# A change to a kernel

A Trainium2 kernel in Tile. Each change is traced through the code before it is run; then its result is given, and at the end why.

## The inputs

From the reference program:

~~~python
D_MODEL = 2048
BATCH = 1
SEQ = 256
DEPTH = 1
LRU_WIDTH = D_MODEL // 2
LRU_HEADS = 8
LRU_BLOCK = LRU_WIDTH // LRU_HEADS
LRU_CONV = 4
LRU_C = 8.0
N_HEADS = 8
N_KV_HEADS = 2
GQA = N_HEADS // N_KV_HEADS
HEAD_DIM = (D_MODEL - LRU_WIDTH) // N_HEADS
ATTN_WIDTH = N_HEADS * HEAD_DIM
KV_WIDTH = N_KV_HEADS * HEAD_DIM
MIX_WIDTH = LRU_WIDTH + ATTN_WIDTH
N_BRANCH = 3
CMP_BLOCK = 32
CMP_STRIDE = 16
SEL_BLOCK = 64
N_SEL = 16
N_LOCAL_SEL = 2
WINDOW = 512
Q_BLOCK = 128
IN_WIDTH = 2 * LRU_WIDTH + ATTN_WIDTH + 6 * KV_WIDTH + N_BRANCH * N_HEADS
D_FF = 3 * D_MODEL
FFN_CONV = 3
EPS = 1e-6
NEG_INF = -1e30
FORCE_SCORE = 1e4
kernel_name = 'hymba_rglru_nsa_convffn_block'
~~~

The reference program's inputs, by name, type and shape:

~~~text
x: float32 [1, 256, 2048]
g_mix: float32 [1, 2048]
w_in: float32 [1, 2048, 4632]
lru_conv_w: float32 [1, 4, 1024]
lru_conv_b: float32 [1, 1024]
lru_wa: float32 [1, 8, 128, 128]
lru_ba: float32 [1, 1024]
lru_wx: float32 [1, 8, 128, 128]
lru_bx: float32 [1, 1024]
lru_lambda: float32 [1, 1024]
cmp_pe_k: float32 [1, 32, 128]
cmp_w1_k: float32 [1, 4096, 128]
cmp_b1_k: float32 [1, 128]
cmp_w2_k: float32 [1, 128, 128]
cmp_pe_v: float32 [1, 32, 128]
cmp_w1_v: float32 [1, 4096, 128]
cmp_b1_v: float32 [1, 128]
cmp_w2_v: float32 [1, 128, 128]
g_lru_out: float32 [1, 1024]
g_attn_out: float32 [1, 1024]
w_out: float32 [1, 2048, 2048]
g_ffn: float32 [1, 2048]
w_up: float32 [1, 2048, 12288]
ffn_conv_w: float32 [1, 3, 6144]
ffn_conv_b: float32 [1, 6144]
w_down: float32 [1, 6144, 2048]
g_final: float32 [2048]
~~~

## The kernel

This version passes the check below.

~~~python
from collections import deque
from contextlib import ExitStack
import concourse.bass as bass
import concourse.tile as tile
from concourse import mybir
from concourse._compat import with_exitstack
from concourse.masks import make_causal_mask, make_identity
F32 = mybir.dt.float32
F32R = mybir.dt.float32r
AF = mybir.ActivationFunctionType
OP = mybir.AluOpType
AX = mybir.AxisListType
P = 128
S = 256
NB = S // P
D = 2048
KT = D // P
LRU = 1024
HEADS = 8
KVH = 2
GQA = HEADS // KVH
FF = 3 * D
NC = 15
CB = 32
CS = 16
EPS = 1e-6
NEG = -1e30
QSCALE = 128 ** -0.5
LOAD = 2048
PART = 1024
LOOK_LOAD = 5
LOOK_SPLIT = 2
FF_CUT = 3
TILE_NS = 655
TAIL = 8
C_X, C_G, C_Q, C_KC, C_VC, C_KS, C_VS, C_KW, C_VW, C_BG = (
    0, 1024, 2048, 3072, 3328, 3584, 3840, 4096, 4352, 4608)
class Part:
    def __init__(self, load, k0, nk, cols, mm, post):
        self.load, self.k0, self.nk, self.cols = load, k0, nk, cols
        self.mm, self.post, self.pre = mm, post, None
        self.hi = self.lo = None
class Lane:
    def __init__(self):
        self.tasks, self.due = deque(), 0
    def add(self, task):
        self.tasks.append(task)
    def run(self, now):
        while self.tasks and self.due <= now:
            try:
                self.due = max(self.due, now - TILE_NS) + next(self.tasks[0])
            except StopIteration:
                self.tasks.popleft()
    def drain(self):
        for t in self.tasks:
            for _ in t:
                pass
        self.tasks.clear()
@with_exitstack
def hymba_block(ctx, tc, x, g_mix, w_in, lru_conv_w, lru_conv_b, lru_wa, lru_ba, lru_wx, lru_bx, lru_lambda,
                cmp_pe_k, cmp_w1_k, cmp_b1_k, cmp_w2_k, cmp_pe_v, cmp_w1_v, cmp_b1_v, cmp_w2_v,
                g_lru_out, g_attn_out, w_out, g_ffn, w_up, ffn_conv_w, ffn_conv_b, w_down, g_final, out):
    nc = tc.nc
    PSUM = bass.MemoryType.PSUM
    pool = lambda name, bufs=1, **kw: ctx.enter_context(tc.tile_pool(name=name, bufs=bufs, **kw))
    cst = pool("cst")
    resp = pool("res")
    acts = pool("acts", 2 * KT // 4)
    rawp = pool("raw", 3)
    hip = pool("hi", 4)
    lop = pool("lo", 4)
    sm = pool("sm", 2)
    ev = pool("ev", 1)
    ps_mm = pool("ps_mm", 2, space=PSUM)
    ps_s = pool("ps_s", 2, space=PSUM)
    ps_t = pool("ps_t", 2, space=PSUM)
    mm = nc.tensor.matmul
    tt = nc.vector.tensor_tensor
    stt = nc.vector.scalar_tensor_tensor
    ts = nc.vector.tensor_scalar
    act = nc.scalar.activation
    ident = cst.tile([P, P], F32, name="ident")
    make_identity(nc, ident)
    xr = resp.tile([P, NB, D], F32, name="xr")
    x3 = x[0].rearrange("(b p) c -> p b c", p=P)
    def load_x(cg):
        nc.sync.dma_start(xr[:, :, cg * 512:(cg + 1) * 512], x3[:, :, cg * 512:(cg + 1) * 512])
    gm_row = cst.tile([KT, P], F32, name="gm_row")
    load_x(0)
    nc.scalar.dma_start(gm_row, g_mix[0].rearrange("(k p) -> k p", p=P))
    warm = rawp.tile([P, LOAD], F32, name="raw")[:, :256]
    nc.vector.memset(warm, 0.0)
    wps = ps_s.tile([P, 512], F32, name="s")
    for _ in range(6):
        mm(wps[:, :256], lhsT=warm[:, :P], rhs=warm, start=True, stop=True)
    mixctx, cmpctx = ExitStack(), ExitStack()
    mix = mixctx.enter_context(tc.tile_pool(name="mix", bufs=1))
    cmpp = cmpctx.enter_context(tc.tile_pool(name="cmpp", bufs=1))
    rows = cmpp.tile([98, P], F32, name="rows")
    frow = cmpp.tile([96, 2, P], F32, name="frow")
    perow = cmpp.tile([64, P], F32, name="perow")
    r128 = lambda v: v.rearrange("(k p) -> k p", p=P)
    def load_vectors():
        q = nc.gpsimd
        q.dma_start(perow[0:32], cmp_pe_k[0])
        q.dma_start(perow[32:64], cmp_pe_v[0])
        q.dma_start(rows[80:81], cmp_b1_k)
        q.dma_start(rows[81:82], cmp_b1_v)
        q.dma_start(rows[0:32], lru_conv_w[0].rearrange("t (k p) -> (t k) p", p=P))
        for r, v in ((32, lru_conv_b), (40, lru_ba), (48, lru_bx), (56, lru_lambda), (64, g_lru_out), (72, g_attn_out)):
            q.dma_start(rows[r:r + 8], r128(v[0]))
        q.dma_start(rows[82:98], r128(g_ffn[0]))
        q.dma_start(frow[:, 0], ffn_conv_w[0, 0:2].rearrange("t (k p) -> (t k) p", p=P))
        q.dma_start(frow[0:48, 1], r128(ffn_conv_w[0, 2]))
        q.dma_start(frow[48:96, 1], r128(ffn_conv_b[0]))
    load_vectors()
    ones = cst.tile([P, 1], F32, name="ones")
    nc.vector.memset(ones, 1.0)
    cmask = cst.tile([P, P], F32, name="cmask")
    make_causal_mask(nc, cmask, mask_val=NEG)
    cval = cst.tile([P, NB, NC], F32, name="cval")
    cneg = cst.tile([P, NB, NC], F32, name="cneg")
    nc.vector.memset(cval, 1.0)
    for b in range(NB):
        nc.gpsimd.affine_select(cval[:, b], cval[:, b], compare_op=OP.is_ge, fill=0.0, base=b * P - (CB - 1),
                                pattern=[[-CS, NC]], channel_multiplier=1)
    ts(cneg, cval, -1.0, -NEG, op0=OP.add, op1=OP.mult)
    gm = cst.tile([P, KT], F32, name="gm")
    vec = cst.tile([P, 98], F32, name="vec")
    fvec = cst.tile([P, 2, 96], F32, name="fvec")
    pe = cst.tile([P, 64], F32, name="pe")
    cols = lambda dst, src, n: (lambda t: (nc.tensor.transpose(t[:, :n], src, ident[:n, :n]),
                                           nc.vector.tensor_copy(dst, t[:, :n])))(ps_t.tile([P, 512], F32, name="pt"))
    cols(gm, gm_row, KT)
    conv_w = lambda tap, t: vec[:, tap * 8 + t:tap * 8 + t + 1]
    conv_b = lambda t: vec[:, 32 + t:33 + t]
    g_lru = lambda t: vec[:, 64 + t:65 + t]
    g_att = lambda t: vec[:, 72 + t:73 + t]
    g_ff = lambda t: vec[:, 82 + t:83 + t]
    f_w = lambda tap, t: fvec[:, tap // 2, (tap % 2) * 48 + t:(tap % 2) * 48 + t + 1]
    f_b = lambda t: fvec[:, 1, 48 + t:49 + t]
    def inv_sqrt(v, y):
        w = v.shape[-1]
        r = sm.tile([P, w], F32, name="rms_r")
        t = sm.tile([P, w], F32, name="rms_t")
        nc.vector.reciprocal(r, v)
        act(r, r, AF.Sqrt)
        if w == 1:
            stt(t, r, v, r, op0=OP.mult, op1=OP.mult)
        else:
            tt(t, r, r, op=OP.mult)
            tt(t, t, v, op=OP.mult)
        ts(t, t, -0.5, 1.5, op0=OP.mult, op1=OP.add)
        tt(y, r, t, op=OP.mult)
    def inv_rms(total, n, name):
        v = sm.tile(total.shape, F32, name="rms_v")
        y = cst.tile(total.shape, F32, name=name)
        ts(v, total, 1.0 / n, EPS, op0=OP.mult, op1=OP.add)
        inv_sqrt(v, y)
        return y
    def across(rs, name):
        t = ps_t.tile([P, 512], F32, name="pt")
        for b in range(NB):
            mm(t[:, b * P:(b + 1) * P], lhsT=rs[:, b:b + 1].to_broadcast([P, P]), rhs=ident, start=True, stop=True)
        r = cst.tile([P, S], F32, name=name)
        nc.vector.tensor_copy(r, t[:, :S])
        return r
    def over_pair(r):
        return r.unsqueeze(1).to_broadcast([P, 2, S])
    def split_new():
        return acts.tile([P, 4, 2, S], F32R, name="act")
    def scratch_new():
        return split_new().bitcast(F32)
    def two_parts(dst, src, gain=None):
        hi, lo = dst[:, 0], dst[:, 1]
        if gain is None:
            act(hi, src, AF.Copy)
            tt(lo, src, hi.bitcast(F32), op=OP.subtract)
        else:
            act(hi, src, AF.Copy, scale=gain)
            stt(lo, src, gain, hi.bitcast(F32), op0=OP.mult, op1=OP.subtract)
    def transpose_in(cg, g, dst):
        for pair in range(2):
            t = ps_t.tile([P, 512], F32, name="pt")
            for j in range(2):
                c = cg * 512 + (pair * 2 + j) * P
                for b in range(NB):
                    nc.tensor.transpose(t[:, j * S + b * P:j * S + (b + 1) * P], xr[:, b, c:c + P], ident)
            for j in range(2):
                i = pair * 2 + j
                two_parts(dst[:, i], t[:, j * S:(j + 1) * S], g(cg * 4 + i))
    junk = cst.tile([P, 512], mybir.dt.bfloat16, name="junk")
    def squares(dst, cg):
        for b in range(NB):
            act(junk, xr[:, b, cg * 512:(cg + 1) * 512], AF.Square, accum_out=dst[:, b, cg:cg + 1])
    parts = []
    lanes = {n: Lane() for n in ("x", "att", "lru", "gate")}
    def group(w, c0, ncols, kts, mm_fn, post, cuts=None, row0=0):
        part_k = PART // ncols
        load_k = LOAD // ncols // part_k * part_k
        cuts = cuts or [min(load_k, kts - k) for k in range(0, kts, load_k)]
        state, mine = {}, []
        for i, n in enumerate(cuts):
            k = sum(cuts[:i])
            src = w[row0 + k * P:row0 + (k + n) * P, c0:c0 + ncols].rearrange("(k p) c -> p k c", p=P)
            ld = {"src": src, "n": n, "cols": ncols, "k0": k, "tile": None, "room": None}
            for j in range(0, n, part_k):
                m = min(part_k, n - j)
                mine.append(Part(ld, k + j, m, ncols, (mm_fn, state, kts), post if k + j + m == kts else None))
        parts.extend(mine)
        return mine
    def emit_load(ld):
        size = ld["n"] * ld["cols"]
        room, at = ld["room"] or ({}, 0)
        t = room["t"] if at else rawp.tile([P, LOAD], F32, name="raw")
        room["t"] = t
        ld["tile"] = t[:, at:at + size].rearrange("p (k c) -> p k c", k=ld["n"])
        nc.sync.dma_start(ld["tile"], ld["src"])
    def emit_split(p):
        if p.pre:
            p.pre()
        i = p.k0 - p.load["k0"]
        src = p.load["tile"][:, i:i + p.nk].rearrange("p k c -> p (k c)")
        hi = hip.tile([P, PART], F32R, name="hi")
        lo = lop.tile([P, PART], F32R, name="lo")
        n = p.nk * p.cols
        act(hi[:, :n], src, AF.Copy)
        tt(lo[:, :n], src, hi[:, :n].bitcast(F32), op=OP.subtract)
        p.hi = hi[:, :n].rearrange("p (k c) -> p k c", k=p.nk)
        p.lo = lo[:, :n].rearrange("p (k c) -> p k c", k=p.nk)
    def run_stream():
        il = isp = 0
        now = 0
        for i, p in enumerate(parts):
            while il < len(parts) and il <= i + LOOK_LOAD:
                if parts[il].load["tile"] is None:
                    emit_load(parts[il].load)
                if il in on_load:
                    on_load[il]()
                il += 1
            while isp < len(parts) and isp <= i + (1 if i < 9 else LOOK_SPLIT if i < len(parts) - 9 else 3):
                emit_split(parts[isp])
                isp += 1
            fn, state, kts = p.mm
            for j in range(p.nk):
                fn(p, j, p.k0 + j, state, kts)
                now += TILE_NS * p.cols // 256
                if p.post and j == p.nk - 1:
                    p.post(state)
                for lane in lanes.values():
                    lane.run(now)
    on_load = {}
    def mm_weights_still(src):
        def fn(p, j, k, st, kts):
            if k == 0:
                st["ps"] = ps_mm.tile([P, 2, 512], F32, name="mm")
            a = src(k)
            last = k == kts - 1
            for m in range(2):
                o = st["ps"][:, m]
                wh, wl = p.hi[:, j, m * P:(m + 1) * P], p.lo[:, j, m * P:(m + 1) * P]
                both = lambda: mm(o, lhsT=wh, rhs=a.rearrange("p a s -> p (a s)"), start=k == 0, stop=last)
                if not last:
                    both()
                mm(o[:, S:], lhsT=wl, rhs=a[:, 0], start=False, stop=False)
                if last:
                    both()
        return fn
    def halves(dst, ps):
        t = ev.tile([P, 2, S], F32, name="ev")
        nc.scalar.copy(t, ps[:, :, S:])
        tt(dst, ps[:, :, :S], t, op=OP.add)
    def normed(a, rs):
        nc.gpsimd.tensor_tensor(a, a, over_pair(shared[rs]), op=OP.mult)
    def mm_weights_move(src):
        def fn(p, j, k, st, kts):
            if k == 0:
                st["ps"] = ps_mm.tile([P, 2, 512], F32, name="mm")
            for b in range(NB):
                moving(st["ps"][:, b, :p.cols], src(k), b, p, j, k, kts)
        return fn
    def moving(o, a, b, p, j, k, kts, keep=lambda ins: ins):
        h, l = a[:, 0, b * P:(b + 1) * P], a[:, 1, b * P:(b + 1) * P]
        keep(mm(o, lhsT=h, rhs=p.hi[:, j], start=k == 0, stop=False))
        mm(o, lhsT=h, rhs=p.lo[:, j], start=False, stop=False)
        mm(o, lhsT=l, rhs=p.hi[:, j], start=False, stop=k == kts - 1)
    xT = []
    xss = cst.tile([P, NB, 4], F32, name="xss")
    shared = {}
    def ready_x(cg):
        xT.append(split_new())
        transpose_in(cg, lambda k: gm[:, k:k + 1], xT[cg])
    def norm_x():
        for cg in range(4):
            squares(xss, cg)
            yield 2000
        cols(pe, perow, 64)
        cols(vec, rows, 98)
        cols(fvec[:, 0], frow[:, 0], 96)
        cols(fvec[:, 1], frow[:, 1], 96)
        tot = sm.tile([P, NB], F32, name="tot")
        nc.vector.tensor_reduce(tot, xss, axis=AX.X, op=OP.add)
        shared["rs"] = inv_rms(tot, D, "rs")
        yield 3000
        shared["rsb"] = across(shared["rs"], "rsb")
        rsq = cst.tile([P, S], F32, name="rsbq")
        nc.vector.tensor_scalar_mul(rsq, shared["rsb"], QSCALE)
        shared["rsbq"] = rsq
        rsh = cst.tile([P, NB], F32, name="rsh")
        nc.vector.tensor_scalar_mul(rsh, shared["rs"], 0.5)
        shared["rsh"] = rsh
        blocks(0)
        yield 1000
        blocks(1)
    tiles_of = lambda src: (lambda k: src[k // 4][:, k % 4])
    still_x, move_x = mm_weights_still(tiles_of(xT)), mm_weights_move(tiles_of(xT))
    kcat = mix.tile([P, KVH, 2, S], F32, name="kcat")
    vnat = [mix.tile([P, NB, 2, 256], F32R, name=f"vnat{i}") for i in range(2)]
    qT = mix.tile([P, HEADS, S], F32, name="qT")
    gates = mix.tile([P, NB, 24], F32, name="gates")
    kcmp = mix.tile([P, KVH * NC], F32, name="kcmp")
    vcmp = [mix.tile([NC, KVH, P], F32R, name=f"vcmp{i}") for i in range(2)]
    kvc = cmpp.tile([P, 2, KVH, S], F32, name="kvc")
    w2 = cmpp.tile([P, 2, P], F32, name="w2")
    kbs = [cmpp.tile([P, CB, 2, KVH * NC], F32R, name=f"kbs{i}") for i in range(2)]
    NST = 4 * KVH * NC
    def post_cmp_in(which):
        def post(st):
            halves(kvc[:, which], st["ps"])
        return post
    def blocks(which):
        nc.gpsimd.tensor_tensor(kvc[:, which], kvc[:, which], over_pair(shared["rsb"]), op=OP.mult)
        src = kvc[:, which].rearrange("p v (n l) -> p l v n", l=CS)
        kb = cmpp.tile([P, CB, KVH * NC], F32, name="kb")
        dst = kb.rearrange("p l (v n) -> p l v n", v=KVH)
        for half in range(2):
            for v in range(KVH):
                off = pe[:, which * CB + half * CS:which * CB + (half + 1) * CS]
                nc.gpsimd.tensor_tensor(dst[:, half * CS:(half + 1) * CS, v], src[:, :, v, half:half + NC],
                                        off.unsqueeze(2).to_broadcast([P, CS, NC]), op=OP.add)
        act(kbs[which][:, :, 0], kb, AF.Copy)
        tt(kbs[which][:, :, 1], kb, kbs[which][:, :, 0].bitcast(F32), op=OP.subtract)
    def mm_cmp(which):
        def fn(p, j, k, st, kts):
            if k % 2:
                return
            if k == 0:
                st["ps"] = ps_s.tile([P, 512], F32, name="s")
            o = st["ps"][:NST, :2 * P]
            w = kbs[which][:, k:k + 2].rearrange("p l a n -> p (l a n)")
            for m, src in enumerate((p.hi, p.lo)):
                mm(o, lhsT=w, rhs=src[:, j:j + 2].rearrange("p k c -> p (k c)"), start=k == 0 and m == 0,
                   stop=k == kts - 2 and m == 1)
        return fn
    def post_cmp(which):
        n = KVH * NC
        def post(st):
            lanes["x"].add(finish_cmp(st["ps"]))
        def finish_cmp(ps):
            ho = cmpp.tile([NST, 2 * P], F32, name="ho")
            nc.vector.tensor_copy(ho, ps[:NST, :2 * P])
            yield 2000
            t = ps_t.tile([P, 512], F32, name="pt")
            nc.tensor.transpose(t[:, :NST], ho[:, P:], ident[:NST, :NST])
            nc.tensor.transpose(t[:, :NST // 2], ho[:NST // 2, :P], ident[:NST // 2, :NST // 2])
            h = cmpp.tile([P, n], F32, name="h")
            nc.vector.tensor_reduce(h, t[:, :NST].rearrange("p (a n) -> p n a", a=4), axis=AX.X, op=OP.add)
            hT = cmpp.tile([P, n], F32, name="hT")
            act(hT, h, AF.Gelu_apprx_tanh, bias=vec[:, 80 + which:81 + which])
            yield 4000
            t = ps_t.tile([P, 512], F32, name="pt")
            if which == 0:
                mm(t[:, :n], lhsT=w2[:, 0], rhs=hT, start=True, stop=True)
                nc.vector.tensor_copy(kcmp, t[:, :n])
            else:
                for v in range(KVH):
                    o = t[:NC, v * P:(v + 1) * P]
                    mm(o, lhsT=hT[:, v * NC:(v + 1) * NC], rhs=w2[:, 1], start=True, stop=True)
                src = t[:NC, :KVH * P].rearrange("p (v d) -> p v d", v=KVH)
                act(vcmp[0], src, AF.Copy)
                tt(vcmp[1], src, vcmp[0].bitcast(F32), op=OP.subtract)
                cmpctx.close()
                open_mixers()
        return post
    def post_keys(br):
        def post(st):
            halves(kcat[:, :, br], st["ps"])
            normed(kcat[:, :, br], "rsb")
        return post
    def post_values(br):
        def post(st):
            for b in range(NB):
                src, rs = st["ps"][:, b, :256], shared["rs"][:, b:b + 1]
                act(vnat[0][:, b, br], src, AF.Copy, scale=rs)
                stt(vnat[1][:, b, br], src, rs, vnat[0][:, b, br].bitcast(F32), op0=OP.mult, op1=OP.subtract)
            if br == 1:
                for b in range(NB):
                    act(gates[:, b], st["ps"][:, b, 256:280], AF.Tanh, scale=shared["rsh"][:, b:b + 1])
                ts(gates, gates, 0.5, 0.5, op0=OP.mult, op1=OP.add)
        return post
    def post_q(i):
        def post(st):
            q = qT[:, 2 * i:2 * i + 2]
            halves(q, st["ps"])
            normed(q, "rsbq")
            if i % 2 == 1:
                yA.append(split_new())
                for b in range(NB):
                    lanes["att"].add(attention(i // 2, b))
        return post
    yA, yL = [], []
    att_sq = cst.tile([P, S], F32, name="att_sq")
    late = {}
    def open_mixers():
        late["at"] = mixctx.enter_context(tc.tile_pool(name="at", bufs=1))
        late["lr"] = mixctx.enter_context(tc.tile_pool(name="lr", bufs=1))
        lam = vec[:, 56:64]
        t = [sm.tile([P, 8], F32, name=f"sp{i}") for i in range(4)]
        sp = cst.tile([P, 8], F32, name="sp")
        stt(t[0], lam, -1.0, lam, op0=OP.mult, op1=OP.max)
        act(t[0], t[0], AF.Exp, scale=-1.0)
        ts(t[1], t[0], 2.0, None, op0=OP.add)
        nc.vector.reciprocal(t[1], t[1])
        tt(t[1], t[0], t[1], op=OP.mult)
        tt(t[2], t[1], t[1], op=OP.mult)
        ts(t[3], t[2], 1.0 / 17, None, op0=OP.mult)
        for n in (15, 13, 11, 9, 7, 5, 3):
            stt(t[3], t[3], 1.0 / n, t[2], op0=OP.add, op1=OP.mult)
        stt(t[3], t[3], 1.0, t[1], op0=OP.add, op1=OP.mult)
        ts(t[0], lam, -1.0, 0.0, op0=OP.mult, op1=OP.max)
        stt(sp, t[3], 2.0, t[0], op0=OP.mult, op1=OP.add)
        late["sp2"] = cst.tile([P, 8], F32, name="sp2")
        late["sp4n"] = cst.tile([P, 8], F32, name="sp4n")
        late["vh"] = cst.tile([P, 16], F32, name="vh")
        nc.vector.tensor_scalar_mul(late["sp2"], sp, 2.0)
        nc.vector.tensor_scalar_mul(late["sp4n"], sp, -4.0)
        nc.vector.tensor_scalar_mul(late["vh"], vec[:, 40:56], 0.5)
    def attention(g, b):
        at = late["at"]
        nk = b + 1
        qs = slice(b * P, (b + 1) * P)
        nm = sm.tile([P, GQA, 2], F32, name="nm")
        tot = sm.tile([P, GQA, 3], F32, name="at_tot")
        cf = sm.tile([P, GQA, 3], F32, name="cf")
        c = ps_s.tile([P, 512], F32, name="s")
        c4 = c[:, :GQA * 16].rearrange("p (h n) -> p h n", h=GQA)[:, :, :NC]
        for h in range(GQA):
            mm(c4[:, h], lhsT=qT[:, g * GQA + h, qs], rhs=kcmp[:, g * NC:(g + 1) * NC], start=True, stop=True)
        pc = at.tile([P, GQA, NC], F32, name="pc")
        cm = sm.tile([P, GQA], F32, name="cm")
        tt(pc, c4, cneg[:, b].unsqueeze(1).to_broadcast([P, GQA, NC]), op=OP.add)
        nc.vector.tensor_reduce(cm, pc, axis=AX.X, op=OP.max)
        tt(pc, pc, cm.unsqueeze(2).to_broadcast([P, GQA, NC]), op=OP.subtract)
        act(pc, pc, AF.Exp)
        nc.vector.tensor_reduce(tot[:, :, 0], pc, axis=AX.X, op=OP.add)
        tt(pc, pc, cval[:, b].unsqueeze(1).to_broadcast([P, GQA, NC]), op=OP.mult)
        yield 700
        w = nk * P
        hpb = 2 // nk
        pr = at.tile([P, GQA, 2, S], F32, name="pr")
        for h0 in range(0, GQA, hpb):
            s = ps_s.tile([P, 512], F32, name="s")
            s4 = s.rearrange("p (h r k) -> p h r k", h=hpb, r=2)
            for i in range(hpb):
                mm(s4[:, i], lhsT=qT[:, g * GQA + h0 + i, qs], rhs=kcat[:, g, :, :w], start=True, stop=True)
            diag = s4[:, :, :, w - P:].rearrange("p h r k -> p (h r) k")
            tt(diag, diag, cmask.unsqueeze(1).to_broadcast([P, hpb * 2, P]), op=OP.add)
            nc.vector.tensor_reduce(nm[:, h0:h0 + hpb], s4, axis=AX.X, op=OP.max, negate=True)
            for i in range(hpb):
                for r in range(2):
                    act(pr[:, h0 + i, r, :w], s4[:, i, r], AF.Exp, bias=nm[:, h0 + i, r:r + 1],
                        accum_out=tot[:, h0 + i, r + 1:r + 2])
            yield 1400
        yield 1000
        nc.vector.reciprocal(cf, tot)
        tt(cf, cf, gates[:, b, g * GQA * 3:(g + 1) * GQA * 3].rearrange("p (h r) -> p h r", r=3), op=OP.mult)
        tt(pc, pc, cf[:, :, 0:1].to_broadcast([P, GQA, NC]), op=OP.mult)
        for r in range(2):
            for h in range(GQA):
                ts(pr[:, h, r, :w], pr[:, h, r, :w], cf[:, h, r + 1:r + 2], None, op0=OP.mult)
            yield 1500
        o = ps_s.tile([P, 512], F32, name="s")
        steps = [(r, k) for r in range(2) for k in range(nk)] + [None]
        before = None
        def weigh(job, first, last):
            kp, p, v = job
            mm(o, lhsT=v[0], rhs=p[0][:kp], start=first, stop=False)
            mm(o, lhsT=v[0], rhs=p[1][:kp], start=False, stop=False)
            mm(o, lhsT=v[1], rhs=p[0][:kp], start=False, stop=last)
        for n, step in enumerate(steps):
            t = ps_t.tile([P, 512], F32, name="pt")
            kp = P if step else NC
            for h in range(GQA):
                src = pr[:, h, step[0], step[1] * P:(step[1] + 1) * P] if step else pc[:, h]
                nc.tensor.transpose(t[:kp, h * P:(h + 1) * P], src, ident)
            pT = [at.tile([P, 512], F32R, name=f"pT{n % 2}{i}") for i in range(2)]
            act(pT[0][:kp], t[:kp], AF.Copy)
            tt(pT[1][:kp], t[:kp], pT[0][:kp].bitcast(F32), op=OP.subtract)
            if before:
                weigh(before, n == 1, False)
            before = kp, pT, [v[:, step[1], step[0], g * P:(g + 1) * P] if step else c[:, g] for v, c in zip(vnat, vcmp)]
            yield 2000
        weigh(before, False, True)
        yield 900
        sq = at.tile([P, 512], F32R, name="pT00").bitcast(F32)
        act(sq, o, AF.Square)
        for h in range(GQA):
            two_parts(yA[g][:, h, :, qs], o[:, h * P:(h + 1) * P], g_att(g * GQA + h))
        nc.gpsimd.tensor_tensor(sq[:, :256], sq[:, :256], sq[:, 256:], op=OP.add)
        nc.gpsimd.tensor_tensor(sq[:, :P], sq[:, :P], sq[:, P:256], op=OP.add)
        if g == 0:
            nc.gpsimd.tensor_copy(att_sq[:, qs], sq[:, :P])
        else:
            nc.gpsimd.tensor_tensor(att_sq[:, qs], att_sq[:, qs], sq[:, :P], op=OP.add)
        yield 1500
        if g == 1 and b == NB - 1:
            yield 5000
            shared["rsA"] = channel_rms(att_sq, "rsA")
    def channel_rms(sq, name):
        t = ps_t.tile([P, 512], F32, name="pt")
        for b in range(NB):
            mm(t[:, b:b + 1], lhsT=sq[:, b * P:(b + 1) * P], rhs=ones, start=True, stop=True)
        tot = sm.tile([P, NB], F32, name="tot")
        nc.vector.tensor_copy(tot, t[:, :NB])
        return inv_rms(tot, LRU, name)
    lru_sq = cst.tile([P, S], F32, name="lru_sq")
    halfway = []
    gated = []
    def post_lru_x(i):
        def post(st):
            xp = late["lr"].tile([P, 2, S + 3], F32, name="xp")
            nc.gpsimd.memset(xp[:, :, 0:3], 0.0)
            halves(xp[:, :, 3:], st["ps"])
            normed(xp[:, :, 3:], "rsb")
            lanes["lru"].add(lru(i, xp))
        return post
    def lru(i, xp):
        lr = late["lr"]
        if i % 2 == 0:
            halfway.append(scratch_new())
        mine = halfway[i // 2][:, (i % 2) * 2:(i % 2) * 2 + 2]
        q, iu = mine[:, :, 0], mine[:, :, 1]
        u, r, e = (lr.tile([P, 2, S], F32, name=n) for n in ("u", "r", "e"))
        wg = lr.tile([P, 2, 2, P], F32, name="wg")
        nc.gpsimd.dma_start(wg[:, 0], lru_wa[0, 2 * i:2 * i + 2].rearrange("h p e -> p h e"))
        nc.gpsimd.dma_start(wg[:, 1], lru_wx[0, 2 * i:2 * i + 2].rearrange("h p e -> p h e"))
        for m in range(2):
            t = 2 * i + m
            nc.gpsimd.tensor_scalar(u[:, m], xp[:, m, 0:S], conv_w(0, t), conv_b(t), op0=OP.mult, op1=OP.add)
            for tap in range(1, 4):
                stt(u[:, m], xp[:, m, tap:tap + S], conv_w(tap, t), u[:, m], op0=OP.mult, op1=OP.add)
            yield 1500
        yield 700
        for m in range(2):
            t = 2 * i + m
            gp = ps_t.tile([P, 512], F32, name="pt")
            for j in range(2):
                mm(gp[:, j * S:(j + 1) * S], lhsT=wg[:, j, m], rhs=u[:, m], start=True, stop=True)
            act(r[:, m], gp[:, :S], AF.Tanh, scale=0.5, bias=late["vh"][:, t:t + 1])
            act(iu[:, m], gp[:, S:], AF.Tanh, scale=0.5, bias=late["vh"][:, 8 + t:9 + t])
            act(e[:, m], r[:, m], AF.Exp, scale=late["sp4n"][:, t:t + 1], bias=late["sp4n"][:, t:t + 1])
            act(r[:, m], r[:, m], AF.Tanh, scale=late["sp2"][:, t:t + 1], bias=late["sp2"][:, t:t + 1])
            yield 1300
        stt(q, e, 1.0, r, op0=OP.add, op1=OP.mult)
        stt(iu, iu, 1.0, u, op0=OP.add, op1=OP.mult)
        yield 1300
    def post_lru_g(i):
        def post(st):
            gt = late["lr"].tile([P, 2, S], F32, name=f"gt{i}")
            halves(gt, st["ps"])
            normed(gt, "rsb")
            gated.append(gt)
            if i == 3:
                lanes["lru"].add(recurrence())
        return post
    def recurrence():
        room = scratch_new()
        ms = [room[:, :, h] for h in range(2)]
        for m, w in zip(ms, halfway):
            stt(m, w[:, :, 0], 2.0, w[:, :, 0], op0=OP.subtract, op1=OP.mult)
            nc.gpsimd.tensor_scalar(w[:, :, 0], w[:, :, 0], -1.0, 1.0, op0=OP.mult, op1=OP.add)
        yield 2600
        for m in ms:
            act(m, m, AF.Sqrt, scale=-0.25)
        yield 1500
        for m, w in zip(ms, halfway):
            tt(w[:, :, 1], w[:, :, 1], m, op=OP.mult)
            yield 1500
            for j in range(4):
                nc.vector.tensor_tensor_scan(m[:, j], w[:, j, 0], w[:, j, 1], 0.0, op0=OP.mult, op1=OP.add)
            yield 2000
        for gt in gated:
            act(gt, gt, AF.Gelu_apprx_tanh)
        yield 2000
        for i, gt in enumerate(gated):
            tt(gt, gt, ms[i // 2][:, (i % 2) * 2:(i % 2) * 2 + 2], op=OP.mult)
            if i % 2 == 0:
                yL.append(split_new())
            for m in range(2):
                two_parts(yL[i // 2][:, (i % 2) * 2 + m], gt[:, m], g_lru(2 * i + m))
            yield 1500
            for m in range(2):
                if i == 0 and m == 0:
                    nc.gpsimd.tensor_tensor(lru_sq, gt[:, 0], gt[:, 0], op=OP.mult)
                else:
                    nc.gpsimd.tensor_tensor(gt[:, m], gt[:, m], gt[:, m], op=OP.mult)
                    nc.gpsimd.tensor_tensor(lru_sq, lru_sq, gt[:, m], op=OP.add)
            yield 1000
        yield 5000
        shared["rsL"] = channel_rms(lru_sq, "rsL")
    hT = []
    hss = cst.tile([P, NB, 4], F32, name="hss")
    def post_out(kind, cg):
        def post(st):
            if cg == 0 and kind == 1:
                for lane in lanes.values():
                    lane.drain()
                mixctx.close()
            sl = slice(cg * 512, (cg + 1) * 512)
            for b in range(NB):
                stt(xr[:, b, sl], st["ps"][:, b], shared["rsL" if kind else "rsA"][:, b:b + 1], xr[:, b, sl], op0=OP.mult, op1=OP.add)
            if kind == 1:
                hT.append(split_new())
                transpose_in(cg, g_ff, hT[cg])
                squares(hss, cg)
                if cg == 3:
                    tot = sm.tile([P, NB], F32, name="tot")
                    nc.vector.tensor_reduce(tot, hss, axis=AX.X, op=OP.add)
                    shared["rsb2"] = across(inv_rms(tot, D, "rs2"), "rsb2")
                    late["ff"] = ctx.enter_context(tc.tile_pool(name="ff", bufs=2))
                    late["gf"] = pool("tail").tile([P, D], F32, name="gf")
                    nc.gpsimd.dma_start(late["gf"], bass.AP(tensor=g_final.tensor, offset=g_final.offset, ap=[[0, P], [1, D]]))
        return post
    FT = FF // P // FF_CUT
    aT = []
    fss = cst.tile([P, NB, 4], F32, name="fss")
    def post_up_u(t0):
        def post(st):
            ff = late["ff"]
            up = ff.tile([P, 2, S + 2], F32, name="up")
            cv = ff.tile([P, 2, S], F32, name="cv")
            nc.gpsimd.memset(up[:, :, 0:2], 0.0)
            halves(up[:, :, 2:], st["ps"])
            normed(up[:, :, 2:], "rsb2")
            for m in range(2):
                t = t0 + m
                ts(cv[:, m], up[:, m, 0:S], f_w(0, t), None, op0=OP.mult)
                stt(cv[:, m], up[:, m, 1:1 + S], f_w(1, t), cv[:, m], op0=OP.mult, op1=OP.add)
                stt(cv[:, m], up[:, m, 2:2 + S], f_w(2, t), cv[:, m], op0=OP.mult, op1=OP.add)
                act(cv[:, m], cv[:, m], AF.Gelu_apprx_tanh, bias=f_b(t))
            normed(cv, "rsb2")
            late["cv"] = cv
        return post
    def post_up_v(t0):
        def post(st):
            cv = late["cv"]
            i = t0 % FT
            if i % 4 == 0:
                aT.append(split_new())
            v = late["ff"].tile([P, 2, S], F32, name="v")
            halves(v, st["ps"])
            tt(v, v, cv, op=OP.mult)
            two_parts(aT[t0 // 4][:, i % 4:i % 4 + 2].rearrange("p k a s -> p a k s"), v)
        return post
    def post_down(piece, cg):
        sl = slice(cg * 512, (cg + 1) * 512)
        def post(st):
            tt(xr[:, :, sl], st["ps"], xr[:, :, sl], op=OP.add)
            if piece == FF_CUT - 1:
                squares(fss, cg)
                for b in range(NB):
                    nc.gpsimd.tensor_tensor(xr[:, b, sl], xr[:, b, sl], late["gf"][:, sl], op=OP.mult)
                if cg == 2:
                    nc.vector.tensor_reduce(fpre, fss[:, :, :3], axis=AX.X, op=OP.add)
                    ts(fpre, fpre, 1.0 / D, EPS, op0=OP.mult, op1=OP.add)
                    act(junk[:, 0:1], ones, AF.Sqrt)
        return post
    fpre = cst.tile([P, NB], F32, name="fpre")
    def mm_tail(p, j, k, st, kts):
        if k == 0:
            st["ps"] = [ps_s.tile([P, 512], F32, name="s") for _ in range(NB)]
            st["rest"] = []
        rest = k >= kts - TAIL
        def one(b, p, j, k):
            moving(st["ps"][b], last_act(k), b, p, j, k, kts, tc.keep_in_program_order)
        one(0, p, j, k)
        if rest:
            st["rest"].append((p, j, k))
        else:
            one(1, p, j, k)
        if k == kts - 1:
            finish(0, st)
            for q in st["rest"]:
                one(1, *q)
            finish(1, st)
    def finish(b, st):
        sl = slice(3 * 512, 4 * 512)
        h = xr[:, b, sl]
        v = sm.tile([P, 1], F32, name="fin_v")
        rs = sm.tile([P, 1], F32, name="fin_rs")
        tt(h, st["ps"][b], h, op=OP.add)
        act(junk, h, AF.Square, accum_out=fss[:, b, 3:4])
        ts(v, fss[:, b, 3:4], 1.0 / D, fpre[:, b:b + 1], op0=OP.mult, op1=OP.add)
        inv_sqrt(v, rs)
        o3 = out[0].rearrange("(b p) c -> p b c", p=P)
        act(xr[:, b, 0:512], xr[:, b, 0:512], AF.Copy, scale=rs)
        nc.vector.tensor_scalar_mul(xr[:, b, 512:1024], xr[:, b, 512:1024], rs)
        nc.sync.dma_start(o3[:, b, 0:1024], xr[:, b, 0:1024])
        act(xr[:, b, 1024:1536], xr[:, b, 1024:1536], AF.Copy, scale=rs)
        stt(h, h, rs, late["gf"][:, sl], op0=OP.mult, op1=OP.mult)
        nc.scalar.dma_start(o3[:, b, 1024:], xr[:, b, 1024:])
    wi, wo, wu, wd = w_in[0], w_out[0], w_up[0], w_down[0]
    def by_turns(a, b):
        n = len(parts) - len(a) - len(b)
        parts[n:] = [p for pair in zip(a, b) for p in pair]
    gk = group(wi, C_KC, 256, KT, still_x, post_cmp_in(0), cuts=[2, 2, 4, 4, 4])
    gv = group(wi, C_VC, 256, KT, still_x, post_cmp_in(1), cuts=[4, 4, 4, 4])
    by_turns(gk[1:], gv)
    for cg in range(4):
        gk[cg + (cg > 0)].pre = lambda cg=cg: ready_x(cg)
    at = 0
    for p in parts:
        at = at if at % LOAD else 0
        if not at:
            room = {}
        p.load["room"] = (room, at)
        at += p.nk * p.cols
    group(wi, C_KS, 256, KT, still_x, post_keys(0))
    by_turns(group(wi, C_KW, 256, KT, still_x, post_keys(1)),
             group(cmp_w1_k[0], 0, P, CB, mm_cmp(0), post_cmp(0)))
    by_turns(group(wi, C_VS, 256, KT, move_x, post_values(0)),
             group(cmp_w1_v[0], 0, P, CB, mm_cmp(1), post_cmp(1)))
    group(wi, C_VW, 280, KT, move_x, post_values(1))
    for i in range(4):
        group(wi, C_Q + i * 256, 256, KT, still_x, post_q(i))
    for i in range(4):
        group(wi, C_X + i * 256, 256, KT, still_x, post_lru_x(i))
    for i in range(4):
        group(wi, C_G + i * 256, 256, KT, still_x, post_lru_g(i))
    for kind, src, row0 in ((0, yA, LRU), (1, yL, 0)):
        for cg in range(4):
            group(wo, cg * 512, 512, LRU // P, mm_weights_move(tiles_of(src)), post_out(kind, cg), row0=row0)
    still_h = mm_weights_still(tiles_of(hT))
    for piece in range(FF_CUT):
        for t0 in range(piece * FT, (piece + 1) * FT, 2):
            group(wu, t0 * P, 256, KT, still_h, post_up_u(t0))
            group(wu, FF + t0 * P, 256, KT, still_h, post_up_v(t0))
        last_act = lambda k, base=piece * FT // 4: aT[base + k // 4][:, k % 4]
        for cg in range(4):
            end = piece == FF_CUT - 1 and cg == 3
            group(wd, cg * 512, 512, FT, mm_tail if end else mm_weights_move(last_act),
                  None if end else post_down(piece, cg), row0=piece * FT * P)
    for cg in range(1, 4):
        on_load[2 * cg] = lambda cg=cg: load_x(cg)
    on_load[0] = lambda: lanes["x"].add(norm_x())
    lanes["x"].due = 6 * 4 * TILE_NS
    w2_load = lambda: [nc.gpsimd.dma_start(w2[:, i], w[0]) for i, w in enumerate((cmp_w2_k, cmp_w2_v))]
    on_load[9] = w2_load
    run_stream()
_INS = ['x', 'g_mix', 'w_in', 'lru_conv_w', 'lru_conv_b', 'lru_wa', 'lru_ba', 'lru_wx', 'lru_bx', 'lru_lambda',
        'cmp_pe_k', 'cmp_w1_k', 'cmp_b1_k', 'cmp_w2_k', 'cmp_pe_v', 'cmp_w1_v', 'cmp_b1_v', 'cmp_w2_v',
        'g_lru_out', 'g_attn_out', 'w_out', 'g_ffn', 'w_up', 'ffn_conv_w', 'ffn_conv_b', 'w_down', 'g_final']
_OUTS = [((1, S, D), 'float32')]
def kernel(**inputs):
    import numpy as _np
    import concourse.bacc as _bacc
    from concourse.bass_utils import run_bass_kernel_spmd as _run
    nc = _bacc.Bacc("TRN2", target_bir_lowering=False, num_devices=1)
    arrays, args = {}, []
    for name in _INS:
        a = _np.ascontiguousarray(inputs[name])
        arrays[f"in_{name}_dram"] = a
        args.append(nc.dram_tensor(f"in_{name}_dram", a.shape, mybir.dt.from_np(a.dtype), kind="ExternalInput").ap())
    for i, (shape, dtype) in enumerate(_OUTS):
        args.append(nc.dram_tensor(f"out_{i}_dram", shape, mybir.dt.from_np(_np.dtype(dtype)), kind="ExternalOutput").ap())
    with tile.TileContext(nc, schedule_with_timeline_sim=True) as tc:
        hymba_block(tc, *args)
    r = _run(nc, [arrays], core_ids=[0])
    return r.results[0]["out_0_dram"]
~~~

## The check

Each version is built for the chip and then run in the instruction-level simulator with its race detector on. The run must end, and the outputs must be finite and agree with the reference within bounds. A version can fail by a data race, a semaphore race, a deadlock, NaN or inf, wrong values, a read of memory that it has not written, or a refusal by the build. The simulator fills memory that was never written with NaN and refuses most reads of bytes that still belong to an earlier tile. Tile gives a tile its slot at its first write; tiles of one tag take their slots in the order in which the code first writes them, while other ready work may be reordered; a deadlock over slots is found when the kernel is built.

## Change 1, to the kernel above

~~~diff
--- before.py
+++ after.py
@@ -250,6 +250,18 @@
                 for lane in lanes.values():
                     lane.run(now)
     on_load = {}
+    def mm_weights_still_plain(src):
+        def fn(p, j, k, st, kts):
+            if k == 0:
+                st["ps"] = ps_mm.tile([P, 2, 512], F32, name="mm")
+            a = src(k)
+            for m in range(2):
+                o = st["ps"][:, m, :S]
+                wh, wl = p.hi[:, j, m * P:(m + 1) * P], p.lo[:, j, m * P:(m + 1) * P]
+                mm(o, lhsT=wh, rhs=a[:, 0], start=k == 0, stop=False)
+                mm(o, lhsT=wh, rhs=a[:, 1], start=False, stop=False)
+                mm(o, lhsT=wl, rhs=a[:, 0], start=False, stop=k == kts - 1)
+        return fn
     def mm_weights_still(src):
         def fn(p, j, k, st, kts):
             if k == 0:
@@ -313,7 +325,7 @@
         yield 1000
         blocks(1)
     tiles_of = lambda src: (lambda k: src[k // 4][:, k % 4])
-    still_x, move_x = mm_weights_still(tiles_of(xT)), mm_weights_move(tiles_of(xT))
+    still_x, move_x = mm_weights_still_plain(tiles_of(xT)), mm_weights_move(tiles_of(xT))
     kcat = mix.tile([P, KVH, 2, S], F32, name="kcat")
     vnat = [mix.tile([P, NB, 2, 256], F32R, name=f"vnat{i}") for i in range(2)]
     qT = mix.tile([P, HEADS, S], F32, name="qT")
@@ -326,7 +338,7 @@
     NST = 4 * KVH * NC
     def post_cmp_in(which):
         def post(st):
-            halves(kvc[:, which], st["ps"])
+            nc.vector.tensor_copy(kvc[:, which], st["ps"][:, :, :S])
         return post
     def blocks(which):
         nc.gpsimd.tensor_tensor(kvc[:, which], kvc[:, which], over_pair(shared["rsb"]), op=OP.mult)
@@ -384,8 +396,7 @@
         return post
     def post_keys(br):
         def post(st):
-            halves(kcat[:, :, br], st["ps"])
-            normed(kcat[:, :, br], "rsb")
+            tt(kcat[:, :, br], st["ps"][:, :, :S], over_pair(shared["rsb"]), op=OP.mult)
         return post
     def post_values(br):
         def post(st):
@@ -400,9 +411,7 @@
         return post
     def post_q(i):
         def post(st):
-            q = qT[:, 2 * i:2 * i + 2]
-            halves(q, st["ps"])
-            normed(q, "rsbq")
+            tt(qT[:, 2 * i:2 * i + 2], st["ps"][:, :, :S], over_pair(shared["rsbq"]), op=OP.mult)
             if i % 2 == 1:
                 yA.append(split_new())
                 for b in range(NB):
@@ -477,7 +486,7 @@
         tt(pc, pc, cf[:, :, 0:1].to_broadcast([P, GQA, NC]), op=OP.mult)
         for r in range(2):
             for h in range(GQA):
-                ts(pr[:, h, r, :w], pr[:, h, r, :w], cf[:, h, r + 1:r + 2], None, op0=OP.mult)
+                (nc.gpsimd.tensor_scalar if r else ts)(pr[:, h, r, :w], pr[:, h, r, :w], cf[:, h, r + 1:r + 2], None, op0=OP.mult)
             yield 1500
         o = ps_s.tile([P, 512], F32, name="s")
         steps = [(r, k) for r in range(2) for k in range(nk)] + [None]
@@ -530,8 +539,7 @@
         def post(st):
             xp = late["lr"].tile([P, 2, S + 3], F32, name="xp")
             nc.gpsimd.memset(xp[:, :, 0:3], 0.0)
-            halves(xp[:, :, 3:], st["ps"])
-            normed(xp[:, :, 3:], "rsb")
+            tt(xp[:, :, 3:], st["ps"][:, :, :S], over_pair(shared["rsb"]), op=OP.mult)
             lanes["lru"].add(lru(i, xp))
         return post
     def lru(i, xp):
@@ -567,8 +575,7 @@
     def post_lru_g(i):
         def post(st):
             gt = late["lr"].tile([P, 2, S], F32, name=f"gt{i}")
-            halves(gt, st["ps"])
-            normed(gt, "rsb")
+            tt(gt, st["ps"][:, :, :S], over_pair(shared["rsb"]), op=OP.mult)
             gated.append(gt)
             if i == 3:
                 lanes["lru"].add(recurrence())
@@ -728,11 +735,13 @@
     group(wi, C_KS, 256, KT, still_x, post_keys(0))
     by_turns(group(wi, C_KW, 256, KT, still_x, post_keys(1)),
              group(cmp_w1_k[0], 0, P, CB, mm_cmp(0), post_cmp(0)))
-    by_turns(group(wi, C_VS, 256, KT, move_x, post_values(0)),
-             group(cmp_w1_v[0], 0, P, CB, mm_cmp(1), post_cmp(1)))
+    still_q = lambda i: group(wi, C_Q + i * 256, 256, KT, still_x, post_q(i))
+    by_turns(still_q(0), group(cmp_w1_v[0], 0, P, CB, mm_cmp(1), post_cmp(1)))
     group(wi, C_VW, 280, KT, move_x, post_values(1))
-    for i in range(4):
-        group(wi, C_Q + i * 256, 256, KT, still_x, post_q(i))
+    still_q(1)
+    group(wi, C_VS, 256, KT, move_x, post_values(0))
+    still_q(2)
+    still_q(3)
     for i in range(4):
         group(wi, C_X + i * 256, 256, KT, still_x, post_lru_x(i))
     for i in range(4):
~~~

### Trace

1. Hunks, in order.
 - `mm_weights_still_plain`: three matmuls per (k, m) into `st["ps"][:, m, :S]`, tag `mm` of `ps_mm`, half of each bank.
 - `still_x` is bound to it. `still_h` keeps the old function.
 - `post_cmp_in`: a Vector copy from PSUM to `kvc`.
 - `post_keys`, `post_q`, `post_lru_x`, `post_lru_g`: one Vector multiply of PSUM by `over_pair(...)`, with `halves` and `normed` gone.
 - `attention`: the scaling of `pr` for r=1 moves to `nc.gpsimd.tensor_scalar`.
 - Group order: q0 by turns with cmp-v, then VW, q1, VS, q2, q3. Before, it was VS by turns with cmp-v, VW, q0 to q3.

2. The plain matmul: does one accumulation group clear the other? The tile is `[P, 2, 512]` F32, so each m fills 2 KiB, one bank. m=0 and m=1 are in different banks. Per bank, k=0 opens with `start=k == 0` on the first matmul only, then come 47 more without it, and the last has `stop=k == kts - 1`. The Trainium skill's page on PSUM says the first matmul's flag clears the bits of its own bank only. At k=0, 7 and 15 the sum is wh·hi + wh·lo + wl·hi, the same three products as before. Columns S and above are not written, and the new readers take only `[:, :, :S]`. The sums are right.

3. The new evacuations: are the operands legal? `tt(kcat[:, :, br], st["ps"][:, :, :S], over_pair(shared["rsb"]), ...)` has one PSUM input, one SBUF input broadcast to `[P, 2, S]`, and an SBUF output of `[P, 2, S]`. The Vector engine may take one PSUM input. The same shapes hold for `qT[:, 2*i:2*i+2]`, `xp[:, :, 3:]` (width S) and `gt`. `kvc[:, which]` is `[P, KVH, S]` and KVH=2.

4. Names: `shared["rsb"]` and `shared["rsbq"]` are set in the same stretch of `norm_x`, before `blocks(0)`. The groups up to the end of KW/cmp-k are in their old places, so the "x" lane reaches them as before. q0's post comes after the KW stretch, and cmp-v reads `kbs[1]` only after `blocks(1)`, which precedes the same stretch. In `by_turns`, q0 has 16/4 = 4 parts and cmp-v has 32/8 = 4 parts, so zip drops none.

5. `nc.gpsimd.tensor_scalar` on `pr` with scalar `cf[:, h, r + 1:r + 2]`: all of it is SBUF, and the kernel already uses that GpSimd call with [P,1] columns in `lru`. The later transposes read `pr` through Tile's dependencies. No PSUM is touched by GpSimd.

6. Does attention find `late["at"]`, `kcmp` and `vcmp`? `finish_cmp(1)` starts at the end of cmp-v and yields 2000 and 4000. VW alone takes 16 tiles of 655*280//256 = 716, which is 11456, before q1 even starts. `open_mixers()` has run by then, and `vcmp` is written just before it, in `finish_cmp(1)`. `gates` and `vnat[..][:, b, 1]` are written by VW's post, before q1. These close.

7. Does attention find `vnat[..][:, b, 0]`? Its only writer is `post_values(0)`, the post of VS, which now stands after q1. Yet `post_q(1)` has `if i % 2 == 1: ... lanes["att"].add(attention(i // 2, b))`, so the g=0 tasks enter the lane at the end of q1 and advance during VS. The question is whether the first `weigh` comes before the end of VS.

8. Run the lane. Let q1 end at now = T. The post runs, then `lane.run(T)`, and the lane's `due` is 0 since it was empty. VS has 16 tiles of 655, so its post is emitted at T+10480. Times below are relative to T, with `due = max(due, now - 655) + yield`. Task b=0 has nk=1 and hpb=2.
 - now 0: cmp scores, yield 700, due 45.
 - now 655: h0=0, yield 1400, due 1445.
 - now 1965: h0=2, yield 1400, due 2845.
 - now 3275: yield 1000, due 3845.
 - now 3930: r=0 scaling, yield 1500, due 5345.
 - now 5895: r=1 scaling, yield 1500, due 6845.
 - now 7205: step (0,0) transposed, `before` set, yield 2000, due 8845.
 - now 9170 (14th tile): step (1,0) transposed, then `weigh(before, n == 1, False)`.

9. At 9170 < 10480 that `weigh` emits `mm(o, lhsT=v[0], rhs=p[0][:kp], ...)`, where v comes from `v[:, step[1], step[0], g * P:(g + 1) * P]` = `vnat[0][:, 0, 0, 0:128]`, then also `vnat[1][:, 0, 0, 0:128]`. The writes `act(vnat[0][:, b, br], src, ...)` with br=0 are emitted two tiles later.

10. Could Tile repair the order? The tile already has its slot from VW's br=1 write, so the read is allowed a place. Dependencies are taken from the order of the code: the read comes first, and the later write waits for it as a write after read. That order is kept on every schedule, so the read sees bytes that nothing wrote. `vnat` belongs to pool `mix`, opened at the start and still open; no earlier printed tile stands in those bytes, so the simulator has them as NaN.

11. Does anything else delay the lane? Only attention tasks enter "att", and nothing is interleaved with VS. A slip of up to 1310 would be needed, and the count uses exact integers (655*256//256 = 655). Task b=1 reaches its own products later, after VS's post, so only b=0's br=0 products are hit.

12. Weighing: the arithmetic, the PSUM banks and the operand rules hold. The fault is the move of VS behind q1: the first `weigh` of attention(0, 0) reads `vnat[..][:, 0, 0]` before its writer, on every schedule. NaN would follow downstream, but the read of unwritten SBUF is met first. The forecast is a failure by a read of memory that was never written.

Verdict before the run: it reads memory that it has not written, or goes out of bounds (chance of passing: 4 in 100).

### Result

The version read memory that it had not written, or went out of bounds.

~~~text
RuntimeError: Attempt to read data for sbuf tensor vnat0_153 (id: 24) accessed memory that's uninitialized
~~~

## Trying a fix

Steps 7 to 10 found this. The message's `vnat0_153` is the `vnat0` tile, whose br=0 half attention(0, 0) reads before `post_values(0)` writes it; the printed message names no columns. VS must precede q1's post, so those two groups trade places.

~~~diff
--- before.py
+++ after.py
@@ -739,6 +739,6 @@
     by_turns(still_q(0), group(cmp_w1_v[0], 0, P, CB, mm_cmp(1), post_cmp(1)))
     group(wi, C_VW, 280, KT, move_x, post_values(1))
+    group(wi, C_VS, 256, KT, move_x, post_values(0))
     still_q(1)
-    group(wi, C_VS, 256, KT, move_x, post_values(0))
     still_q(2)
     still_q(3)
~~~

`post_values(0)` and `post_values(1)` are now both emitted before `post_q(1)` adds any attention task, so every `vnat` read follows its write. From q1 onward the group order is that of the passing kernel, so the lane reaches `rsA` as before, and the order of `acts` tiles is unchanged. No tile is added. What remains is a hidden fault in the plain matmuls, the Vector evacuations or the GpSimd scaling, none of which shows one in the code. Chance of passing: 92 in 100.

The patched version passed the check.

The run confirms that with `post_values(0)` emitted ahead of q1's post the program passes; the patched version was not run on a chip. The patch cures the fault and gives up only VS's place after q1, where the g=0 scores and softmax of task b=0 were emitted during VS. "VS must precede q1's post" is too strong: VS's post has to precede only the first `weigh`. No run tested the other hunks singly.

## Why change 1 failed

The deciding rule comes from the code: `Lane.run` compares `due` with `now` and checks no input, so the write of a value consumed there must be emitted earlier in the stream. Tile orders dependent accesses to the same bytes as written. In the passing kernel VS and VW both preceded every q group, which protected these lines. On a chip the values would not be V either (not run): the matmul would take whatever SBUF held there as V.

The trace in hindsight. Steps 7 to 9 decided it: the moved writer, the lane run by hand to 9170 against 10480, and the exact slice. Recounting gives the same due values, and 14 × 655 = 9170. The result bears out step 10: the order was not repaired, and the bytes counted as uninitialized. The patched version keeps the plain matmuls, the new evacuations and the GpSimd scaling, which agrees with steps 2 to 5 in the simulator.

To carry over. When a weight group is moved in a stream whose lanes advance by a time count, run the lane's yields against the moved group's post, and check that every read of its data, in a lane or in another post, is emitted only after that post.
